# A change to a kernel

A Trainium2 kernel in Tile. Each change is traced through the code before it is run; then its result is given, and at the end why.

## The inputs

From the reference program:

~~~python
D_MODEL = 1024
BATCH = 1
SEQ = 1024
DEPTH = 1
DEC_BATCH = 8
DEC_SEQ = 4
PAST_LEN = 2048
PAGE_SIZE = 128
N_HEADS = 8
N_KV_HEADS = 2
HEAD_DIM = 64
GQA_GROUP = N_HEADS // N_KV_HEADS
ATTN_WIDTH = N_HEADS * HEAD_DIM
KV_WIDTH = N_KV_HEADS * HEAD_DIM
WINDOW = 128
CHUNK = 128
N_GATE_GROUPS = 4
GMLP_WIDTH = D_MODEL - ATTN_WIDTH
GROUP_CH = GMLP_WIDTH // N_GATE_GROUPS
PROJ_WIDTH = ATTN_WIDTH + 2 * KV_WIDTH + 2 * GMLP_WIDTH
D_FF = 2816
RMS_EPS = 1e-6
FFN_RESIDUAL = 0.5
kernel_name = "hymba_gmlp_swa_sink_macaron_step"
_first_inputs = setup_inputs
_narrow_inputs = setup_inputs
~~~

The reference program's inputs, by name, type and shape:

~~~text
x_prompt: float32 [1, 1024, 1024]
x_sample: float32 [8, 4, 1024]
cache_k: float32 [1, 8, 128, 2, 64]
cache_v: float32 [1, 8, 128, 2, 64]
ffn1_norm: float32 [1, 1024]
ffn1_w_gate: float32 [1, 1024, 2816]
ffn1_w_up: float32 [1, 1024, 2816]
ffn1_w_down: float32 [1, 2816, 1024]
mix_norm: float32 [1, 1024]
w_in: float32 [1, 1024, 1792]
attn_sinks: float32 [1, 8]
gmlp_v_norm: float32 [1, 4, 128]
gmlp_w_spatial: float32 [1, 4, 128, 128]
gmlp_b_spatial: float32 [1, 4, 128]
attn_out_norm: float32 [1, 512]
gmlp_out_norm: float32 [1, 512]
w_out: float32 [1, 1024, 1024]
ffn2_norm: float32 [1, 1024]
ffn2_w_gate: float32 [1, 1024, 2816]
ffn2_w_up: float32 [1, 1024, 2816]
ffn2_w_down: float32 [1, 2816, 1024]
final_norm: float32 [1024]
~~~

## The kernel

This version passes the check below. Parts that the changes do not touch are left out, as marked.

~~~python
from collections import deque
from contextlib import ExitStack
import numpy as np
import concourse.bass as bass
import concourse.tile as tile
from concourse import bacc, mybir
from concourse.bass_utils import run_bass_kernel_spmd
from concourse.masks import make_identity
F32 = mybir.dt.float32
F32R = mybir.dt.float32r
BF16 = mybir.dt.bfloat16
I32 = mybir.dt.int32
AF = mybir.ActivationFunctionType
ALU = mybir.AluOpType
AX = mybir.AxisListType
# ... lines 16 to 27 stand in the diff
STEPS = {1: (4, 7), 2: (2, 7)}
LAT = {"rstd": 9.0, "gate": 14.7, "qk": 8.5, "pt": 2.5, "gelu": 7.2, "squares": 7.6, "sample": 12, "burst": 6.5, "keys": 9.6, "norm": 6.5, "factors": 10}
# ... lines 30 to 49 stand in the diff
        def __init__(self, nm, n, dt=F32):
            self.t = [dtile(f"{nm}{i}", dt=dt) for i in range(n // 2)]
        def __call__(self, k, o, n):
            return self.t[k // 2][:, k % 2, o:o + n]
    ones = cp.tile([128, 128], F32, name="ones")
    V.memset(ones, 1.0)
    ident = cp.tile([128, 128], F32, name="ident")
# ... lines 57 to 73 stand in the diff
            for j, (a, b) in enumerate(((0, xh), (0, xl), (1, xh))):
                c = wcol(k)
                PE.matmul(p[:, :n], lhsT=w[a][:, c:c + 128], rhs=b(k, o, n), start=(3 * i + j == 0), stop=(3 * i + j == last))
    def tiny_rsqrt(a, n):
        b, c = small("gr", 5)[:, :n], small("gt", 5)[:, :n]
        V.tensor_scalar(c.bitcast(I32), a.bitcast(I32), 1, None, op0=ALU.arith_shift_right)
# ... lines 80 to 84 left out
    def rstd(acc, o, n, mul, eps, put):
        full, rest = n // 128, n % 128
        nj = full + (rest > 0)
# ... lines 88 to 107 left out
    def squares(acc, x, o, n, first, add=None, on=None):
# ... lines 109 to 115 left out
    class Prep:
        def __init__(self, X, g0, plan):
            self.X, self.g0, self.plan = X, g0, plan
            self.hi, self.lo, self.acc = [None] * 2, [None] * 2, [None] * 2
            self.units, self.wait, self.gen, self.known = [0, 0], [[], []], [None] * 2, [False] * 2
        def split(self, h, k):
            n = T[h]
            if k == 0:
                self.hi[h] = Quad(f"xh{h}", 8, F32R)
                self.lo[h] = Quad(f"xl{h}", 8, F32R)
            x, hi = self.X[h](k, 0, n), self.hi[h](k, 0, n)
            g = gains[:, self.g0 + k:self.g0 + k + 1]
            i = S.activation(hi, x, AF.Copy, scale=g)
            V.scalar_tensor_tensor(self.lo[h](k, 0, n), x, g, hi.bitcast(F32), op0=ALU.mult, op1=ALU.subtract)
            return i
        def square(self, h, k, add=None, on=None):
# ... lines 132 to 134 left out
        def chunk(self, h, k):
            self.split(h, k)
            self.square(h, k)
        def evac(self, h, fn):
            self.units[h] += 1
            self.wait[h].append(fn)
            for hh in self.plan.get(sum(self.units), ()):
                if self.gen[hh] is None:
                    self.gen[hh] = self.factors(hh)
                next(self.gen[hh])
            for hh in range(2):
                if self.known[hh]:
                    for f in self.wait[hh]:
                        f()
                    self.wait[hh] = []
        def factors(self, h):
            def put(p, o):
                t = T0[h] + o
                S.copy(rst[:, t:t + p.shape[-1]], p)
            g = rstd(self.acc[h], 0, T[h], 1.0 / D, 1e-6, put)
            yield next(g)
            y = next(g)
            self.known[h] = True
# ... lines 158 to 233 stand in the diff
        for k in range(8):
# ... lines 235 to 249 stand in the diff
        for h in range(8):
            V.tensor_scalar_mul(alibi[:, h, :], dist, -(2.0 ** -(h + 1)))
        load(sinks, A["sinks"])
        load(bsp, A["bsp"])
        load(wt, A["wt"])
        load(bss, A["bss"])
# ... lines 256 to 264 stand in the diff
        def later(self, gen, wait=None):
            if wait is not None:
                self.active.append((self.now + wait, False, gen))
            else:
                self.pending.append(gen)
        def step(self, must=False):
# ... lines 271 to 291 left out
                self.step(must=True)
    I = Interleave()
    finished, have_v = {}, set()
    def count(h, which, of):
        finished[h, which] = finished.get((h, which), 0) + 1
# ... lines 297 to 303 stand in the diff
        S.activation(s[:, :n], y, AF.Square, scale=GELU_A)
        V.scalar_tensor_tensor(s[:, :n], s[:, :n], 1.0, y, op0=ALU.add, op1=ALU.mult)
        S.activation(s[:, :n], s[:, :n], AF.Tanh, scale=GELU_C)
        V.scalar_tensor_tensor(y, s[:, :n], 1.0, y, op0=ALU.add, op1=ALU.mult)
    def proj(P, h, kind, i, w, rate):
# ... lines 309 to 313 left out
        for hh, o, n in HPIECES[h]:
            p = pst("pp")
            mm3(p, n, w, P.hi[h], P.lo[h], range(8), o)
            def evac(o=o, n=n, pp=p[:, :n]):
                r = rs(h, o, n)
                if kind == "k":
                    V.tensor_mul(KT[:, T0[h] + o:T0[h] + o + n], pp, r)
                elif kind == "v":
                    V.tensor_mul(y[:, o:o + n], pp, r)
                elif kind == "q":
                    V.scalar_tensor_tensor(QT[h](i, o, n), pp, 0.125, r, op0=ALU.mult, op1=ALU.mult)
                elif kind == "u":
                    gelu2(UT[h](i, o, n), pp, r, n)
                else:
# ... lines 328 to 394 stand in the diff
        pm = pst("pm")
        for j in range(nj):
            PE.matmul(pm[:, j * np_:(j + 1) * np_], lhsT=gn[:, j, :], rhs=w[:, g, :], start=True, stop=True)
        n = nj * np_
        m = tmp("mix")
        mv = m[:, :n].rearrange("p (j i) -> p j i", j=nj)
        V.scalar_tensor_tensor(mv, pm[:, :n].rearrange("p (j i) -> p j i", j=nj), gains[:, 40 + g:41 + g], bias[:, g:g + 1, :].to_broadcast([128, nj, np_]), op0=ALU.mult, op1=ALU.add)
        u = UT[h](g, o, n)
        V.scalar_tensor_tensor(u, m[:, :n], 0.5, u, op0=ALU.mult, op1=ALU.mult)
    def attention(b, c):
# ... lines 405 to 419 stand in the diff
                V.tensor_tensor_reduce(Pt[:, g, :nk], s[:, i * 256:i * 256 + nk], alibi[:, hd, 256 - nk:], 1.0, sinks[:, hd:hd + 1], ALU.add, ALU.max, mx[:, g:g + 1])
        V.tensor_scalar_mul(nm, mx, -1.0)
        for g in range(4):
            S.activation(Pt[:, g, :nk], Pt[:, g, :nk], AF.Exp, bias=nm[:, g:g + 1], accum_out=sm[:, g:g + 1])
        V.tensor_add(mx, nm, sinks[:, 4 * c:4 * c + 4])
        S.activation(mx, mx, AF.Exp)
        V.tensor_add(sm, sm, mx)
        V.reciprocal(sm, sm)
# ... lines 428 to 434 stand in the diff
                PE.transpose(pt[:, g * 128:(g + 1) * 128], Pt[:, g, kc * 128:(kc + 1) * 128], ident)
            S.copy(PT[:, kc, :], pt)
# ... lines 437 to 511 stand in the diff
        return (QT[h], 16) if which == 0 else (UT[h], 20)
    def norm_out(h, which):
        src, _ = raw_out(h, which)
        n = T[h]
        acc, r = tmp("oacc"), tmp("orst")
# ... lines 517 to 522 left out
    def split_out(h, which):
        I.until(lambda: finished.get((h, which)) is True)
        src, g0 = raw_out(h, which)
        n = T[h]
        hi, lo = Quad(f"ah{which}", 4, F32R), Quad(f"al{which}", 4, F32R)
        parts[h][which] = hi, lo
# ... lines 529 to 532 left out
    def out_proj(h, which, i, w, prep, rate):
        hi, lo = parts[h][which]
        for d in (2 * i, 2 * i + 1):
            for hh, o, n in HPIECES[h]:
                p = pst("pw")
                mm3(p, n, w, hi, lo, range(4), o, lambda k: (4 * (d % 2) + k) * 128)
                def evac(d=d, o=o, n=n, p=p):
                    t = tmp("wo")
                    V.tensor_mul(t[:, :n], p[:, :n], orst[h][which][:, o:o + n])
                    x = X[h](d, o, n)
                    G.tensor_add(x, x, t[:, :n])
                    if which == 0 and (h, o, n) == HPIECES[h][-1]:
                        prep(h, d)
                held.append(evac)
                I(n * 12 / 2400, rate)
                if len(held) > 4:
                    I.until(lambda: (h, which) in done)
# ... lines 550 to 576 stand in the diff
        I.width = 1 if t == "p" and h == 0 else 2
# ... lines 578 to 603 stand in the diff
            fin[piece] = tmp("facc")
        squares(fin[piece], X[h](d, o, n), 0, n, d == 0, V if piece == 2 else G)
        if ends and d in STEPS[piece]:
            next(ends[0])
            if d == STEPS[piece][1]:
# ... lines 609 to 611 left out
        def put(p, o2):
# ... lines 613 to 615 left out
            for k in range(8):
                x, g = X[h](k, o + o2, m), gains[:, 32 + k:33 + k]
                if k in ON_POOL[piece]:
                    S.activation(x, x, AF.Copy, scale=g)
                    G.tensor_mul(x, x, r[:, :m])
                else:
                    V.scalar_tensor_tensor(x, x, g, p if piece == 2 else r[:, :m], op0=ALU.mult, op1=ALU.mult)
# ... lines 623 to 629 stand in the diff
    return np.concatenate([np.arange(64) + 64 * (4 * c + g) for g in range(4) for c in range(2)])
# ... lines 631 to 653 stand in the diff
    a["w_in"] = _ktile(np.concatenate([w[:, 512:768], w[:, :512][:, hd], w[:, 768:]], axis=1))
    w = i["w_out"][0]
    a["w_out"] = np.concatenate([w[:512][hd], w[512:]]).reshape(2, 4, 128, 4, 2, 128).transpose(0, 3, 2, 4, 1, 5).reshape(2, 4, 128, 1024)
    out_norm = np.concatenate([i["attn_out_norm"][0][hd], i["gmlp_out_norm"][0]])
# ... lines 658 to 669 stand in the diff
    a["cvK"] = cv.transpose(1, 0, 2)
    q, k = np.arange(128)[:, None], np.arange(256)[None]
    d = 128 + q - k
    a["dist"] = np.where((d >= 0) & (d < 128), d, NEG)
# ... lines 674 to 688 stand in the diff
        build(nc, tc, ctx, aps)
    return nc
def kernel(**inputs):
# ... lines 692 to 698 stand in the diff
            kv[0], kv[1], r["scv"].reshape(1, 8, 4, 512))
~~~

## The check

Each version is built for the chip and then run in the instruction-level simulator with its race detector on. The run must end, and the outputs must be finite and agree with the reference within bounds. A version can fail by a data race, a semaphore race, a deadlock, NaN or inf, wrong values, a read of memory that it has not written, or a refusal by the build. The simulator fills memory that was never written with NaN and refuses most reads of bytes that still belong to an earlier tile. Tile gives a tile its slot at its first write; tiles of one tag take their slots in the order in which the code first writes them, while other ready work may be reordered; a deadlock over slots is found when the kernel is built.

## Change 1, to the kernel above

~~~diff
--- before.py
+++ after.py
@@ -16,12 +16,15 @@
 PSUM = bass.MemoryType.PSUM
 D = 1024
 NF = 22
+NP = 11
 NT = 1056
-T = [512, 544]
-T0 = [0, 512]
-PIECES = [(0, 0, 512), (1, 0, 256), (1, 256, 288)]
-HPIECES = [[p for p in PIECES if p[0] == h] for h in range(2)]
-GROUPS = [list(range(i, min(i + 4, NF))) for i in range(0, NF, 4)]
+H = 528
+PC = 264
+T = [H, H]
+T0 = [0, H]
+HPIECES = [[(h, 0, PC), (h, PC, PC)] for h in range(2)]
+KEPT = [9, 10]
+DOWN = [[9], [10, 0], [1, 2], [3, 4], [5, 6], [7, 8]]
 NEG = 1.0e30
 RATE = [0.5, 0.67, 0.7, 0.5]
 ON_POOL = {0: (1, 3, 5, 7), 1: (0, 1, 3, 4, 6, 7), 2: (2, 5)}
@@ -30,20 +33,35 @@
 GELU_A = 0.044715 ** 0.5
 GELU_C = 0.7978845608028654
 def build(nc, tc, ctx, A):
-    dbl = ctx.enter_context(tc.tile_pool(name="dbl", bufs=33))
-    wp = ctx.enter_context(tc.tile_pool(name="w", bufs=3))
+    dbl = ctx.enter_context(tc.tile_pool(name="dbl", bufs=30))
+    gp = ctx.enter_context(tc.tile_pool(name="g", bufs=4))
+    wp = ctx.enter_context(tc.tile_pool(name="w", bufs=8))
     cp = ctx.enter_context(tc.tile_pool(name="c", bufs=1))
-    tp = ctx.enter_context(tc.tile_pool(name="tmp", bufs=8))
+    tp = ctx.enter_context(tc.tile_pool(name="tmp", bufs=9))
     sp = ctx.enter_context(tc.tile_pool(name="small", bufs=4))
-    ps = ctx.enter_context(tc.tile_pool(name="ps", bufs=8, space=PSUM))
+    dram = ctx.enter_context(tc.tile_pool(name="dram", bufs=1, space=bass.MemoryType.DRAM))
+    psum = ctx.enter_context(ExitStack())
+    def psum_pool(banks):
+        nonlocal ps
+        psum.close()
+        ps = psum.enter_context(tc.tile_pool(name=f"ps{banks}", bufs=8 // banks, space=PSUM, reuse_waits="tile"))
+    ps = None
+    psum_pool(2)
     V, S, G, PE = nc.vector, nc.scalar, nc.gpsimd, nc.tensor
     load = nc.sync.dma_start
-    def dtile(nm, shape=(128, 2, 544), dt=F32):
+    def dtile(nm, shape=(128, 2, H), dt=F32):
         return dbl.tile(list(shape), dt, tag="d", name=nm)
+    def gtile(nm, shape=(128, 2, H)):
+        return gp.tile(list(shape), F32, tag="g", name=nm)
     def tmp(nm, dt=F32):
-        return tp.tile([128, 544], dt, tag="tmp", name=nm)
+        return tp.tile([128, H], dt, tag="tmp", name=nm)
     def pst(nm):
         return ps.tile([128, 512], F32, tag="ps", name=nm)
+    def pst2(nm):
+        t = ps.tile([128, 2, 512], F32, tag="ps", name=nm)
+        return t[:, :, :PC]
+    def halves(x):
+        return x.rearrange("p (j n) -> p j n", j=2)
     def small(nm, n=4, p=128):
         return sp.tile([p, n], F32, tag=f"s_{nm}", name=nm, bufs=1 if nm[0] == "s" else 2 if nm[0] == "g" else 3)
     class Quad:
@@ -57,17 +75,23 @@
     make_identity(nc, ident[:])
     gains = cp.tile([128, 44], F32, name="gains")
     rst = cp.tile([128, NT], F32, name="rst")
-    def wload(src, parts=1, lo_on=None):
-        raw = wp.tile([128, 1024], F32, tag="raw", name="raw", bufs=2)
-        hi = wp.tile([128, 1024], F32R, tag="whi", name="whi")
-        lo = wp.tile([128, 1024], F32R, tag="wlo", name="wlo")
-        n = 1024 // parts
-        for i in range(parts):
-            c = slice(i * n, (i + 1) * n)
-            load(raw[:, c], src[:, c])
-            S.copy(hi[:, c], raw[:, c])
-            (lo_on or V).tensor_sub(lo[:, c], raw[:, c], hi[:, c].bitcast(F32))
+    def raw_load(src, n=1024):
+        raw = wp.tile([128, 1024], F32, tag="raw", name="raw", bufs=5)
+        load(raw[:, :n], src)
+        return raw
+    def wtile(nm, shape=(128, 2, 512)):
+        return wp.tile(list(shape), F32R, tag="w", name=nm)
+    def wload(src, lo_on=None):
+        raw = raw_load(src)
+        hi, lo = wtile("whi", (128, 1024)), wtile("wlo", (128, 1024))
+        S.copy(hi, raw)
+        (lo_on or V).tensor_sub(lo, raw, hi.bitcast(F32))
         return hi, lo
+    def wsplit(src):
+        w = wtile("wb")
+        S.copy(w[:, 0], src)
+        V.tensor_sub(w[:, 1], src, w[:, 0].bitcast(F32))
+        return w
     def mm3(p, n, w, xh, xl, ks, o, wcol=lambda k: k * 128):
         last = 3 * len(ks) - 1
         for i, k in enumerate(ks):
@@ -158,76 +182,243 @@
             yield y
     def rs(h, o, n):
         return rst[:, T0[h] + o:T0[h] + o + n]
-    def ffn(X, P, wgu, wd, w0, w1, done):
-        def gate(f, w, hs):
-            for h, o, n in hs:
-                p = pst("pg")
-                mm3(p, n, w, P.hi[h], P.lo[h], range(8), o)
-                def evac(h=h, o=o, n=n, p=p):
-                    r = rs(h, o, n)
-                    a = tmp("A")
-                    V.tensor_mul(a[:, :n], p[:, :n], r)
-                    S.activation(a[:, :n], a[:, :n], AF.Silu)
-                    V.tensor_mul(a[:, :n], a[:, :n], r)
-                    As[f, h, o] = a
-                P.evac(h, evac)
-        def up(f, fi, w, hs):
-            for h, o, n in hs:
-                p = pst("pu")
-                mm3(p, n, w, P.hi[h], P.lo[h], range(8), o)
-                def evac(h=h, o=o, n=n, p=p):
-                    a = As.pop((f, h, o))
-                    V.tensor_mul(a[:, :n], p[:, :n], a[:, :n])
-                    S.copy(HH[h](fi, o, n), a[:, :n])
-                    V.tensor_sub(HL[h](fi, o, n), a[:, :n], HH[h](fi, o, n).bitcast(F32))
-                P.evac(h, evac)
-        As = {}
-        for gi, fs in enumerate(GROUPS):
-            F = len(fs)
-            HH = [Quad("hh", F, F32R) for _ in range(2)]
-            HL = [Quad("hl", F, F32R) for _ in range(2)]
-            for fi, f in enumerate(fs):
-                if f == 0:
-                    for h in range(2):
-                        gate(f, w0, HPIECES[h])
-                        up(f, fi, w1, HPIECES[h])
-                    continue
-                gate(f, wload(wgu[f, 0]), PIECES)
-                up(f, fi, wload(wgu[f, 1]), PIECES)
+    class Blocks:
+        def __init__(self, src):
+            self.r1, self.r2 = raw_load(src[:, :1024]), raw_load(src[:, 1024:])
+            self.w = {}
+        def plain(self):
+            a22, a11, a21, a12 = self.r1[:, :512], self.r1[:, 512:], self.r2[:, :512], self.r2[:, 512:]
+            return {k: wsplit(x) for k, x in (("11", a11), ("12", a12), ("21", a21), ("22", a22))}
+        def sums(self):
+            a22, a11, a21, a12 = self.r1[:, :512], self.r1[:, 512:], self.r2[:, :512], self.r2[:, 512:]
+            self.w["a"] = wsplit(a11)
+            s13 = wp.tile([128, 1024], F32, tag="raw", name="s13", bufs=5)
+            V.tensor_add(s13.rearrange("p (j n) -> p j n", j=2), self.r1.rearrange("p (j n) -> p j n", j=2), a21.unsqueeze(1).to_broadcast([128, 2, 512]))
+            V.tensor_add(a21, s13[:, :512], a11)
+            self.w["s2"] = wsplit(a21)
+            self.w["s1"] = wsplit(s13[:, :512])
+            self.w["s3"] = wsplit(s13[:, 512:])
+            self.w["12"] = wsplit(a12)
+            self.w["22"] = wsplit(a22)
+            s4 = tmp("s4")[:, :512]
+            V.tensor_add(s4, a21, a12)
+            self.w["s4"] = wsplit(s4)
+            return self
+    def operands(X, g0):
+        b = {(i, j): [X[j].t[2 * i + kk] for kk in range(2)] for i in range(2) for j in range(2)}
+        out = {}
+        def norm(i, j):
+            for kk in range(2):
+                for c in range(2):
+                    x, k = b[i, j][kk][:, c], 4 * i + 2 * kk + c
+                    V.scalar_tensor_tensor(x, x, gains[:, g0 + k:g0 + k + 1], rs(j, 0, H), op0=ALU.mult, op1=ALU.mult)
+        def split(nm, src):
+            out[nm] = []
+            for kk in range(2):
+                hi, lo = dtile("th", dt=F32R), dtile("tl", dt=F32R)
+                S.copy(hi, src[kk])
+                V.tensor_sub(lo, src[kk], hi.bitcast(F32))
+                out[nm].append((hi, lo))
+        def each(f):
+            for kk in range(2):
+                f(kk)
+        b11, b12, b21, b22 = b[0, 0], b[0, 1], b[1, 0], b[1, 1]
+        norm(0, 0)
+        split("a", b11)
+        norm(0, 1)
+        each(lambda kk: V.tensor_sub(b11[kk], b11[kk], b12[kk]))
+        split("s1", b11)
+        norm(1, 1)
+        each(lambda kk: V.scalar_tensor_tensor(b11[kk], b11[kk], -1.0, b22[kk], op0=ALU.mult, op1=ALU.subtract))
+        split("s2", b11)
+        each(lambda kk: V.tensor_sub(b12[kk], b22[kk], b12[kk]))
+        split("s3", b12)
+        norm(1, 0)
+        split("12", b21)
+        each(lambda kk: V.scalar_tensor_tensor(b21[kk], b11[kk], -1.0, b21[kk], op0=ALU.mult, op1=ALU.subtract))
+        split("22", b21)
+        split("s4", b22)
+        return out
+    def ffn(X, P, wgu, wd, residual, first, done):
+        hid = dram.tile([NP, 2, 128, 2, H], F32, name="hid")
+        kept = {}
+        def put_away(p, ga, gb):
+            if p in KEPT:
+                kept[p] = ga, gb
+                return
+            load(hid[p, 0], ga)
+            load(hid[p, 1], gb)
+        def product(row, w, h):
+            p = pst2("pg")
+            for j in range(2):
+                for k in range(8):
+                    wk, c = w[f"{row + 1}{k // 4 + 1}"], k % 4 * 128
+                    for i, (a, b) in enumerate(((0, P.hi), (0, P.lo), (1, P.hi))):
+                        PE.matmul(p[:, j], lhsT=wk[:, a, c:c + 128], rhs=b[h](k, j * PC, PC), start=(k == 0 and i == 0), stop=(k == 7 and i == 2))
+            return p
+        def gate(row, w, h, ga):
+            p = product(row, w, h)
+            a = ga[:, h]
+            src = p
+            if not P.known[h]:
+                S.copy(halves(a), p)
+                src = halves(a)
+            def evac():
+                r = rs(h, 0, H)
+                V.tensor_mul(halves(a), src, halves(r))
+                S.activation(a, a, AF.Silu)
+                V.tensor_mul(a, a, r)
+            P.evac(h, evac)
+        def up(row, w, h, ga, raw):
+            p = product(row, w, h)
+            src = p
+            if not P.known[h]:
+                src = halves(raw[:, h])
+                S.copy(src, p)
+            P.evac(h, lambda: V.tensor_mul(halves(ga[:, h]), src, halves(ga[:, h])))
+        wg, wu = first
+        ga, gb, raw = gtile("ga"), gtile("gb"), dtile("raw_up")
+        for h in range(2):
+            gate(0, wg, h, ga)
+            up(0, wu, h, ga, raw)
+        for h in range(2):
+            gate(1, wg, h, gb)
+        for h in range(2):
+            up(1, wu, h, gb, raw)
+        put_away(0, ga, gb)
+        B = operands(X, P.g0)
+        units = [(p, m) for p in range(1, NP) for m in range(2)]
+        W, st = {}, {}
+        def prepare(n):
+            if n < len(units):
+                W[n] = Blocks(wgu[units[n]]).sums().w
+        def mm(ps_, n, nm, start):
+            w, b = W[n][nm], B[nm]
+            for j in range(2):
+                for kk in range(4):
+                    for i, (a, c) in enumerate(((0, 0), (0, 1), (1, 0))):
+                        PE.matmul(ps_[:, j], lhsT=w[:, a, kk * 128:(kk + 1) * 128], rhs=b[kk // 2][c][:, kk % 2, j * PC:(j + 1) * PC],
+                                  start=(start and kk == 0 and i == 0), stop=(kk == 3 and i == 2), skip_group_check=True)
+        def keep(nm, p):
+            t = tmp(nm)
+            S.copy(halves(t), p)
+            return t
+        def begin(n):
+            if n < len(units):
+                st[n] = pst2("pa")
+                mm(st[n], n, "a", True)
+        G_ = {}
+        prepare(0)
+        begin(0)
+        for n, (p, m) in enumerate(units):
+            a = st.pop(n)
+            s = keep("s", a)
+            if m == 0:
+                G_[p] = gtile("ga"), gtile("gb")
+            ga, gb = G_[p]
+            def out(dst, c, t, neg):
+                if m == 0:
+                    V.tensor_add(halves(dst), c, halves(t))
+                    return
+                x = tmp("x")
+                V.tensor_add(halves(x), c, halves(t))
+                if neg:
+                    V.scalar_tensor_tensor(dst, x, -1.0, dst, op0=ALU.mult, op1=ALU.mult)
+                else:
+                    V.tensor_mul(dst, x, dst)
+            mm(a, n, "s2", False)
+            u = keep("u", a)
+            c = pst2("pc")
+            mm(c, n, "s1", True)
+            mm(a, n, "s3", False)
+            v = keep("v", a)
+            prepare(n + 1)
+            out(gb[:, 1], c, v, True)
+            b = pst2("pb")
+            mm(b, n, "12", True)
+            out(ga[:, 0], b, s, False)
+            begin(n + 1)
+            mm(a, n, "22", False)
+            if m == 0:
+                S.activation(halves(gb[:, 0]), a, AF.Silu, scale=-1.0)
+                S.activation(gb[:, 1], gb[:, 1], AF.Silu, scale=-1.0)
+            else:
+                V.scalar_tensor_tensor(halves(gb[:, 0]), a, -1.0, halves(gb[:, 0]), op0=ALU.mult, op1=ALU.mult)
+            mm(c, n, "s4", False)
+            out(ga[:, 1], c, u, False)
+            if m == 0:
+                S.activation(ga, ga, AF.Silu)
+            else:
+                put_away(p, *G_.pop(p))
+            W.pop(n)
+        def parts(x):
+            hi, lo = dtile("hh", dt=F32R), dtile("hl", dt=F32R)
+            S.copy(hi, x)
+            V.tensor_sub(lo, x, hi.bitcast(F32))
+            return hi, lo
+        def hidden(pairs):
+            out = []
+            for p in pairs:
+                for i in range(2):
+                    if p in kept:
+                        x = kept[p][i]
+                    else:
+                        x = gtile("hf")
+                        tc.keep_in_program_order(load(x, hid[p, i]))
+                    out.append(parts(x))
+            return out
+        hh = hidden(DOWN[0])
+        for h in range(2):
+            X[h] = Quad(f"x{h}", 8)
+        for k in range(8):
+            for h in range(2):
+                tc.keep_in_program_order(load(X[h](k, 0, H), residual(k, h)))
+        for gi, pairs in enumerate(DOWN):
+            F = 2 * len(pairs)
             per = 8 // F
-            def down(w, d, h, o, n):
-                p = pst("pd")
-                mm3(p, n, w, HH[h], HL[h], range(F), o, lambda k: (k * per + d % per) * 128)
-                x = X[h](d, o, n)
-                V.scalar_tensor_tensor(x, p[:, :n], 0.5, x, op0=ALU.mult, op1=ALU.add)
+            def down(w, d, h, j0, nj):
+                p = pst2("pd")
+                for j in range(j0, j0 + nj):
+                    for k in range(F):
+                        c = (k * per + d % per) * 128
+                        for i, (a, b) in enumerate(((0, 0), (0, 1), (1, 0))):
+                            PE.matmul(p[:, j - j0], lhsT=w[a][:, c:c + 128], rhs=hh[k][b][:, h, j * PC:(j + 1) * PC], start=(k == 0 and i == 0), stop=(k == F - 1 and i == 2))
+                x = X[h](d, j0 * PC, nj * PC).rearrange("p (j n) -> p j n", j=nj)
+                V.scalar_tensor_tensor(x, p[:, :nj], 0.5, x, op0=ALU.mult, op1=ALU.add)
             tiles = [wd[gi, :, t * 1024:(t + 1) * 1024] for t in range(F)]
-            if gi + 1 < len(GROUPS):
+            if gi + 1 < len(DOWN):
+                nxt = hidden(DOWN[gi + 1])
                 for t in range(F):
                     w = wload(tiles[t])
                     for d in range(t * per, (t + 1) * per):
-                        for h, o, n in PIECES:
-                            down(w, d, h, o, n)
+                        for h in range(2):
+                            down(w, d, h, 0, 2)
+                hh = nxt
             else:
-                ws = [wload(s) for s in tiles]
-                for h, o, n in [PIECES[0], PIECES[2], PIECES[1]]:
+                ws = [wload(x) for x in tiles]
+                for h, j0, nj in ((0, 0, 2), (1, 0, 1), (1, 1, 1)):
                     for d in range(8):
-                        down(ws[d // per], d, h, o, n)
-                        done(h, o, n, d)
+                        down(ws[d // per], d, h, j0, nj)
+                        done(h, j0 * PC, nj * PC, d)
+    def plain_weights(wgu):
+        g = Blocks(wgu[0, 0]).plain()
+        return g, Blocks(wgu[0, 1]).plain()
     X = [Quad(f"x{h}", 8) for h in range(2)]
-    P1 = Prep(X, 0, {5: [0], 6: [0, 1], 7: [1]})
+    P1 = Prep(X, 0, {3: [0], 4: [0, 1], 5: [1]})
     load(gains, A["gains"])
-    load(X[0](0, 0, T[0]), A["x"][0, :, :T[0]])
-    w0 = wload(A["f1_gu"][0, 0], parts=4)
-    pw = pst("warm")
+    load(X[0](0, 0, H), A["x"][0, :, :H])
+    gb_ = Blocks(A["f1_gu"][0, 0])
+    pw = pst2("warm")
     for _ in range(10):
-        PE.matmul(pw[:, :128], lhsT=ones, rhs=ones, start=True, stop=True)
+        PE.matmul(pw[:, 0, :128], lhsT=ones, rhs=ones, start=True, stop=True)
     for k in range(1, 8):
-        load(X[0](k, 0, T[0]), A["x"][k, :, :T[0]])
+        load(X[0](k, 0, H), A["x"][k, :, :H])
+    first = [gb_.plain()]
     for k in range(8):
         P1.split(0, k)
-    w1 = wload(A["f1_gu"][0, 1])
+    first.append(Blocks(A["f1_gu"][0, 1]).plain())
     for k in range(8):
-        load(X[1](k, 0, T[1]), A["x"][k, :, T0[1]:])
+        load(X[1](k, 0, H), A["x"][k, :, H:])
     for k in range(8):
         i = P1.split(1, k)
     with tc.issue_after(i.ins):
@@ -235,15 +426,6 @@
             P1.square(0, k, on=G)
         for k in range(8):
             P1.square(1, k, V)
-    alibi = dtile("alibi", (128, 8, 256), BF16)
-    sinks = cp.tile([128, 8], F32, name="sinks")
-    gate_c = dtile("gate_c", (128, 2, 4, 128))
-    bsp, wt = gate_c[:, 0], gate_c[:, 1]
-    bss = cp.tile([128, 4, 32], F32, name="bss")
-    wts = cp.tile([32, 4, 32], F32, name="wts")
-    sinks_s = cp.tile([128, 1], F32, name="sinks_s")
-    KT = cp.tile([128, NT], F32, name="KT")
-    VT = cp.tile([128, 9, 128], F32, name="VT")
     def mixer_consts():
         dist = tmp("dist")[:, :256]
         load(dist, A["dist"])
@@ -256,9 +438,9 @@
         load(wts, A["wts"])
         load(sinks_s, A["sinks_s"])
         G.affine_select(out=wt, in_=wt, compare_op=ALU.is_ge, fill=0.0, base=0, pattern=[[0, 4], [1, 128]], channel_multiplier=-1)
-        w4 = wts.rearrange("p g (b t) -> p g b t", b=8)
-        G.affine_select(out=w4, in_=w4, compare_op=ALU.is_ge, fill=0.0, base=0, pattern=[[0, 4], [4, 8], [1, 4]], channel_multiplier=-1)
-        G.affine_select(out=w4, in_=w4, compare_op=ALU.is_ge, fill=0.0, base=0, pattern=[[0, 4], [-4, 8], [0, 4]], channel_multiplier=1)
+        w4 = wts.rearrange("p g (b t) -> p g b t", b=4)
+        G.affine_select(out=w4, in_=w4, compare_op=ALU.is_ge, fill=0.0, base=0, pattern=[[0, 4], [4, 4], [1, 4]], channel_multiplier=-1)
+        G.affine_select(out=w4, in_=w4, compare_op=ALU.is_ge, fill=0.0, base=0, pattern=[[0, 4], [-4, 4], [0, 4]], channel_multiplier=1)
     class Interleave:
         def __init__(self):
             self.pending, self.active, self.now, self.credit, self.width = deque(), [], 0.0, 0.0, 2
@@ -297,7 +479,7 @@
         if finished[h, which] == of:
             finished[h, which] = True
             I.later(norm_out(h, which), wait=LAT["norm"])
-    QT, UT, GNS = [None] * 2, [None] * 2, [None]
+    QT, UT, GNS = [None] * 2, [None] * 2, [None] * 2
     def gelu2(y, p, r, n):
         s = tmp("gs")
         V.tensor_mul(y, p, r)
@@ -328,67 +510,63 @@
                     gelu2(y[:, o:o + n], pp, r, n)
             P.evac(h, evac)
             I(n * 24 / 2400, rate)
-        if kind == "k" and h == 1:
-            I.later(new_keys(), wait=LAT["keys"])
+        if kind == "k":
+            I.later(new_keys(h), wait=LAT["keys"])
         if kind == "v":
             I.later(values(h, y), wait=LAT["keys"])
         if kind == "g":
             I.later(spatial(h, i, y), wait=LAT["gelu"])
-    def new_keys():
+    def new_keys(h):
         p = pst("pt")
-        PE.transpose(p[:, 0:128], KT[:, 896:1024], ident)
-        PE.transpose(p[:32, 128:256], KT[:, 1024:1056], ident)
         t = tmp("kt")
-        S.copy(t[:, :128], p[:, :128])
-        S.copy(t[:32, 128:256], p[:32, 128:256])
-        load(A["pk"], t[:, :128])
-        load(A["skn"], t[:32, 128:256])
+        if h == 1:
+            PE.transpose(p[:, 0:128], KT[:, H + 384:H + 512], ident)
+            S.copy(t[:, :128], p[:, :128])
+            load(A["pk"], t[:, :128])
+        PE.transpose(p[:16, 128:256], KT[:, T0[h] + 512:T0[h] + 528], ident)
+        S.copy(t[:16, 128:256], p[:16, 128:256])
+        load(A["skn"][16 * h:16 * h + 16], t[:16, 128:256])
         yield 0.2, 0
-    def token_major(h, y):
-        p, p2 = pst("pt"), None
+    def token_major(y):
+        p, p2 = pst("pt"), pst("pt2")
         for j in range(4):
             PE.transpose(p[:, j * 128:(j + 1) * 128], y[:, j * 128:(j + 1) * 128], ident)
-        if h == 1:
-            p2 = pst("pt2")
-            PE.transpose(p2[:32, :128], y[:, 512:544], ident)
+        PE.transpose(p2[:16, :128], y[:, 512:528], ident)
         return p, p2
     def values(h, y):
-        p, p2 = token_major(h, y)
+        p, p2 = token_major(y)
         S.copy(VT[:, 4 * h:4 * h + 4, :], p.rearrange("p (j c) -> p j c", j=4))
+        S.copy(VS[:, h, :], p2[:16, :128])
         if h == 1:
-            S.copy(VT[:32, 8, :], p2[:32, :128])
             load(A["pv"], VT[:, 7, :])
-            load(A["svn"], VT[:32, 8, :])
+        load(A["svn"][16 * h:16 * h + 16], VS[:, h, :])
         have_v.add(h)
         yield 0.5, 0
     def spatial(h, g, y):
-        p, p2 = token_major(h, y)
+        p, p2 = token_major(y)
         gn = tmp("gn")[:, :512].rearrange("p (j c) -> p j c", j=4)
         rows = [(p, j, 128, gn[:, j, :]) for j in range(4)]
-        if h == 1:
-            if g == 0:
-                GNS[0] = tmp("gns")[:32, :512].rearrange("p (g c) -> p g c", g=4)
-            gns = GNS[0][:, g:g + 1, :]
-            rows.append((p2, 0, 32, gns[:, 0, :]))
+        if g == 0:
+            GNS[h] = tmp("gns")[:16, :512].rearrange("p (g c) -> p g c", g=4)
+        gns = GNS[h][:, g:g + 1, :]
+        rows.append((p2, 0, 16, gns[:, 0, :]))
         n = len(rows)
         ss, junk = small("gss", 5), tmp("junk")
-        if h == 1:
-            V.memset(ss, 1.0)
+        V.memset(ss, 1.0)
         for i, (src, j, m, _) in enumerate(rows):
             S.activation(junk[:m, :128], src[:m, j * 128:(j + 1) * 128], AF.Square, accum_out=ss[:m, i:i + 1])
         V.tensor_scalar(ss[:, :n], ss[:, :n], 1.0 / 128, 4e-6, op0=ALU.mult, op1=ALU.add)
         tiny_rsqrt(ss[:, :n], n)
         for i, (src, j, m, dst) in enumerate(rows):
             V.tensor_scalar_mul(dst, src[:m, j * 128:(j + 1) * 128], ss[:m, i:i + 1])
-        if h == 1 and g == 3:
-            vn = tmp("vn")[:32, :512].rearrange("p (g c) -> p g c", g=4)
+        if g == 3:
+            vn = tmp("vn")[:16, :512].rearrange("p (g c) -> p g c", g=4)
             load(vn, A["vn"])
-            V.tensor_mul(vn, vn, GNS[0])
-            load(A["scv"], vn)
+            V.tensor_mul(vn, vn, GNS[h])
+            load(A["scv"][16 * h:16 * h + 16], vn)
         yield 0.5, LAT["gate"]
         gate_mix(h, g, gn, 128, 4, bsp, wt, 0)
-        if h == 1:
-            gate_mix(h, g, gns, 32, 1, bss, wts, 512)
+        gate_mix(h, g, gns, 16, 1, bss, wts, 512)
         count(h, 1, 4)
         yield 0.9, 0
     def gate_mix(h, g, gn, np_, nj, bias, w, o):
@@ -405,15 +583,21 @@
         h, o = b // 4, 128 * (b % 4)
         assert h in have_v
         nk = 256 if b else 128
-        ks = 128 * (b - 1) if b else 0
         rows = slice(64 * c, 64 * c + 64)
-        Pt = dtile("P", (128, 4, 256))
+        ks = T0[h] + o - 128 if b else 0
+        keys = KT[rows, ks:ks + nk]
+        if b == 4:
+            keys = KT[rows, 384:672].rearrange("p (a k) -> p a k", a=2)[:, :, :128]
+        Pt = gtile("P", (128, 4, 256))
         mx, nm, sm = small("mx"), small("nm"), small("den")
         for j in range(2):
             s = pst("sc")
             for i in range(2):
                 g = 2 * j + i
-                PE.matmul(s[:, i * 256:i * 256 + nk], lhsT=QT[h](g, o, 128)[rows], rhs=KT[rows, ks:ks + nk], start=True, stop=True)
+                out = s[:, i * 256:i * 256 + nk]
+                if b == 4:
+                    out = out.rearrange("p (a k) -> p a k", a=2)
+                PE.matmul(out, lhsT=QT[h](g, o, 128)[rows], rhs=keys, start=True, stop=True)
             for i in range(2):
                 g = 2 * j + i
                 hd = 4 * c + g
@@ -428,7 +612,7 @@
         for g in range(4):
             V.tensor_scalar_mul(Pt[:, g, :nk], Pt[:, g, :nk], sm[:, g:g + 1])
         yield 1.8, LAT["qk"]
-        PT = dtile("PT", (128, 2, 512))
+        PT = gtile("PT", (128, 2, 512))
         for kc in range(nk // 128):
             pt = pst("ptr")
             for g in range(4):
@@ -437,75 +621,60 @@
         yield 0.9, LAT["pt"]
         po = pst("po")
         for kc in range(nk // 128):
-            PE.matmul(po, lhsT=VT[:, ks // 128 + kc, :], rhs=PT[:, kc, :], start=(kc == 0), stop=(kc == nk // 128 - 1))
+            PE.matmul(po, lhsT=VT[:, max(b - 1, 0) + kc, :], rhs=PT[:, kc, :], start=(kc == 0), stop=(kc == nk // 128 - 1))
         for t in range(2):
             S.copy(QT[h].t[t][rows, :, o:o + 128], po[rows, t * 256:(t + 1) * 256].rearrange("p (g q) -> p g q", g=2))
-        count(h, 0, 8 + h)
+        count(h, 0, 9)
         yield 1.7, 1
-    def sample_attention():
-        ck = dtile("ck", (128, 8, 128))
-        load(ck, A["ckT"])
-        bc = tmp("bc")[:, :128]
-        load(bc, A["sb_c"])
-        bn = tmp("bn")[:, :64].rearrange("p (j k) -> p j k", j=2)
-        load(bn, A["sb_n"])
-        bd = tmp("bd")[:, :256].rearrange("p (b r) -> p b r", b=8)
+    def sample_attention(h):
+        ck = dtile("ck", (128, 4, 128))
+        load(ck, A["ckT"][:, 4 * h:4 * h + 4, :])
+        bc = tmp("bc")[:, :144]
+        load(bc, A["sb"])
+        bd = tmp("bd")[:, :128].rearrange("p (b r) -> p b r", b=4)
         G.memset(bd, 0.0)
         for c in range(2):
             rows = slice(64 * c, 64 * c + 64)
             for g in range(4):
-                G.tensor_copy(bd[rows, :, 16 * c + 4 * g:16 * c + 4 * g + 4], QT[1](g, 512, 32)[rows].rearrange("p (b t) -> p b t", b=8))
+                G.tensor_copy(bd[rows, :, 16 * c + 4 * g:16 * c + 4 * g + 4], QT[h](g, 512, 16)[rows].rearrange("p (b t) -> p b t", b=4))
         yield 0.0, 8
         s = pst("ssc")
-        for j in range(2):
-            for i in range(4):
-                r = slice(32 * i, 32 * i + 32)
-                PE.matmul(s[r, j * 128:(j + 1) * 128], lhsT=bd[:, 4 * j + i, :], rhs=ck[:, 4 * j + i, :], start=True, stop=True, tile_position=(0, r.start))
-            PE.matmul(s[:, 256 + j * 32:288 + j * 32], lhsT=bd[:, 4 * j:4 * j + 4, :].rearrange("p b r -> p (b r)"), rhs=KT[:, 1024:1056], start=True, stop=True)
-        Sx = tmp("Sx")
-        Sc, Sn = Sx[:, :256].rearrange("p (j k) -> p j k", j=2), Sx[:, 256:320].rearrange("p (j k) -> p j k", j=2)
-        V.tensor_add(Sc, s[:, :256].rearrange("p (j k) -> p j k", j=2), bc.unsqueeze(1).to_broadcast([128, 2, 128]))
-        V.tensor_add(Sn, s[:, 256:320].rearrange("p (j k) -> p j k", j=2), bn)
-        mc, mn, es = (small(x, 2) for x in ("smc", "smn", "ses"))
-        V.tensor_reduce(mc, Sc, axis=AX.X, op=ALU.max)
-        V.tensor_reduce(mn, Sn, axis=AX.X, op=ALU.max)
-        V.tensor_max(mc, mc, mn)
+        for i in range(4):
+            r = slice(32 * i, 32 * i + 32)
+            PE.matmul(s[r, :128], lhsT=bd[:, i, :], rhs=ck[:, i, :], start=True, stop=True, tile_position=(0, r.start))
+        PE.matmul(s[:, 128:144], lhsT=bd.rearrange("p b r -> p (b r)"), rhs=KT[:, T0[h] + 512:T0[h] + 528], start=True, stop=True)
+        Sx = tmp("Sx")[:, :144]
+        V.tensor_add(Sx, s[:, :144], bc)
+        mc, es, sm = (small(x, 1) for x in ("smc", "ses", "ssm"))
+        V.tensor_reduce(mc, Sx, axis=AX.X, op=ALU.max)
         V.tensor_scalar(mc, mc, sinks_s, -1.0, op0=ALU.max, op1=ALU.mult)
-        sm = small("ssm", 4)
-        for j in range(2):
-            S.activation(Sc[:, j], Sc[:, j], AF.Exp, bias=mc[:, j:j + 1], accum_out=sm[:, j:j + 1])
-            S.activation(Sn[:, j], Sn[:, j], AF.Exp, bias=mc[:, j:j + 1], accum_out=sm[:, 2 + j:3 + j])
+        S.activation(Sx, Sx, AF.Exp, bias=mc, accum_out=sm)
         S.activation(es, mc, AF.Exp, bias=sinks_s)
-        V.tensor_add(es, es, sm[:, 0:2])
-        V.tensor_add(es, es, sm[:, 2:4])
+        V.tensor_add(es, es, sm)
         V.reciprocal(es, es)
-        for j in range(2):
-            V.tensor_scalar_mul(Sc[:, j], Sc[:, j], es[:, j:j + 1])
-            V.tensor_scalar_mul(Sn[:, j], Sn[:, j], es[:, j:j + 1])
-        cv = dtile("cv", (128, 8, 128))
-        load(cv, A["cvK"])
-        yield 2.5, LAT["sample"]
+        V.tensor_scalar_mul(Sx, Sx, es)
+        cv = dtile("cv", (128, 4, 128))
+        load(cv, A["cvK"][:, 4 * h:4 * h + 4, :])
+        yield 1.5, LAT["sample"]
         p1 = pst("sp1")
-        p2 = pst("sp2")
-        for j in range(2):
-            PE.transpose(p1[:, j * 128:(j + 1) * 128], Sc[:, j], ident)
-            PE.transpose(p2[:32, j * 128:(j + 1) * 128], Sn[:, j], ident)
-        t1, t2 = tmp("spt"), tmp("snt")
-        S.copy(t1[:, :256], p1[:, :256])
-        S.copy(t2[:32, :256], p2[:32, :256])
-        yield 0.4, 3
+        PE.transpose(p1[:, :128], Sx[:, :128], ident)
+        PE.transpose(p1[:16, 128:256], Sx[:, 128:144], ident)
+        t1 = tmp("spt")
+        S.copy(t1[:, :128], p1[:, :128])
+        S.copy(t1[:16, 128:256], p1[:16, 128:256])
+        yield 0.2, 3
         po = pst("spo")
-        PE.matmul(po[:, :256], lhsT=VT[:32, 8, :], rhs=t2[:32, :256], start=True, stop=False)
-        for b in range(8):
+        PE.matmul(po[:, :128], lhsT=VS[:, h, :], rhs=t1[:16, 128:256], start=True, stop=False)
+        for b in range(4):
             c = slice(b * 32, (b + 1) * 32)
-            PE.matmul(po[:, c], lhsT=cv[:, b, :], rhs=t1[:, c], start=False, stop=(b == 7))
-        pv = po[:, :256].rearrange("p (b c g t) -> p c g b t", b=8, c=2, g=4)
+            PE.matmul(po[:, c], lhsT=cv[:, b, :], rhs=t1[:, c], start=False, stop=(b == 3))
+        pv = po[:, :128].rearrange("p (b c g t) -> p c g b t", b=4, c=2, g=4)
         for c in range(2):
             rows = slice(64 * c, 64 * c + 64)
             for g in range(4):
-                V.tensor_copy(QT[1](g, 512, 32)[rows].rearrange("p (b t) -> p b t", b=8), pv[rows, c, g])
-        count(1, 0, 9)
-        yield 1.5, 2
+                V.tensor_copy(QT[h](g, 512, 16)[rows].rearrange("p (b t) -> p b t", b=4), pv[rows, c, g])
+        count(h, 0, 9)
+        yield 0.8, 2
     parts, done = [[None, None], [None, None]], set()
     orst, held = [[None, None], [None, None]], []
     def raw_out(h, which):
@@ -550,27 +719,39 @@
                 if (h, which) in done:
                     while held:
                         held.pop(0)()
-    Pm, P2 = Prep(X, 8, {2: [0], 3: [0], 4: [1], 6: [1]}), Prep(X, 24, {3: [1], 5: [1]})
+    Pm, P2 = Prep(X, 8, {2: [0], 4: [0], 8: [1], 12: [1]}), Prep(X, 24, {2: [1], 4: [1]})
     def to_mixer(h, o, n, d):
         if h == 0:
             Pm.chunk(h, d)
         elif o == 0:
             Pm.split(h, d)
-    ffn(X, P1, A["f1_gu"], A["f1_d"], w0, w1, to_mixer)
+    ffn(X, P1, A["f1_gu"], A["f1_d"], lambda k, h: A["x"][k, :, T0[h]:T0[h] + H], first, to_mixer)
+    alibi = dtile("alibi", (128, 8, 256), BF16)
+    psum_pool(1)
+    sinks = cp.tile([128, 8], F32, name="sinks")
+    gate_c = dtile("gate_c", (128, 2, 4, 128))
+    bsp, wt = gate_c[:, 0], gate_c[:, 1]
+    bss = cp.tile([128, 4, 16], F32, name="bss")
+    wts = cp.tile([16, 4, 16], F32, name="wts")
+    sinks_s = cp.tile([128, 1], F32, name="sinks_s")
+    KT = dtile("KT", (128, NT))
+    VT = dtile("VT", (128, 8, 128))
+    VS = cp.tile([16, 2, 128], F32, name="VS")
     kinds = [("k", 0), ("v", 0)] + [(t, i) for t in "qug" for i in range(4)]
     jobs = [("p", h, kind, i) for h in range(2) for kind, i in kinds] + [("o", h, which, i) for h in range(2) for which in (1, 0) for i in range(4)]
-    jobs.append(("f", 0, "", 0))
+    spill = dram.tile([8, 128, NT], F32, name="spill")
+    def final(h, d):
+        P2.chunk(h, d)
+        load(spill[d, :, T0[h]:T0[h] + H], X[h](d, 0, H))
     def weight(t, h, kind, i):
-        if t == "f":
-            return wload(A["f2_gu"][0, 0])
         return wload(A["w_in"][{"k": 0, "v": 1, "q": 2, "u": 6, "g": 10}[kind] + i] if t == "p" else A["w_out"][kind, i], lo_on=G if t == "p" and i else None)
     w = weight(*jobs[0])
     wnext = weight(*jobs[1])
     for k in range(8):
         Pm.square(1, k)
-    for job, ahead in zip(jobs, jobs[1:]):
+    for job, ahead in zip(jobs, jobs[1:] + [None]):
         if job != jobs[0]:
-            wnext = weight(*ahead)
+            wnext = weight(*ahead) if ahead else None
         t, h, kind, i = job
         if job == jobs[2]:
             mixer_consts()
@@ -578,26 +759,26 @@
         if t == "p":
             proj(Pm, h, kind, i, w, RATE[h])
             if (kind, i) == ("q", 3):
-                if h == 1:
-                    I.later(sample_attention())
+                I.later(sample_attention(h))
                 for b in range(4 * h, 4 * h + 4):
                     for c in range(2):
                         I.later(attention(b, c))
         else:
             if parts[h][kind] is None:
                 split_out(h, kind)
-            out_proj(h, kind, i, w, P2.chunk, RATE[2 + h])
+            out_proj(h, kind, i, w, final, RATE[2 + h])
             if i == 1 and (h, kind) in ((0, 1), (0, 0)):
                 split_out(h if kind else 1, 1 - kind)
         if (t, h, kind, i) == ("o", 0, 0, 3):
             I.later(P2.factors(0), wait=LAT["factors"])
         w = wnext
     I.until(lambda: P2.known[0])
-    w0, w1 = w, wload(A["f2_gu"][0, 1])
+    psum_pool(2)
+    first = plain_weights(A["f2_gu"])
     load(A["skc"], A["ck"][:, 4:128, :])
     load(A["svc"], A["cv"][:, 4:128, :])
     fin, ends = {}, []
-    order = [PIECES[0], PIECES[2], PIECES[1]]
+    order = [(0, 0, H), (1, 0, PC), (1, PC, PC)]
     def last(h, o, n, d):
         piece = order.index((h, o, n))
         if d == 0:
@@ -623,7 +804,7 @@
                 t = T0[h] + o + o2
                 load(A["y"][k, :, t:t + m], x)
         ends.append(rstd(fin[piece], 0, n, 1.0 / D, 1e-6, put))
-    ffn(X, P2, A["f2_gu"], A["f2_d"], w0, w1, last)
+    ffn(X, P2, A["f2_gu"], A["f2_d"], lambda k, h: spill[k, :, T0[h]:T0[h] + H], first, last)
     for _ in ends[0]:
         pass
 def _heads():
@@ -631,23 +812,29 @@
 def _ktile(w):
     n = w.shape[1] // 128
     return w.reshape(8, 128, n, 128).transpose(2, 1, 0, 3).reshape(n, 128, 1024)
+def _blocks(w):
+    b = w.reshape(2, 4, 128, 2, NP, 128).transpose(4, 3, 0, 2, 1, 5).reshape(NP, 2, 2, 128, 512)
+    return np.concatenate([b[:, 1, 1], b[:, 0, 0], b[:, 1, 0], b[:, 0, 1]], axis=2)
 def _down(w):
-    out = np.zeros((len(GROUPS), 128, 4096), np.float32)
-    for i, fs in enumerate(GROUPS):
+    out = np.zeros((len(DOWN), 128, 4096), np.float32)
+    for i, pairs in enumerate(DOWN):
+        fs = [f for p in pairs for f in (p, p + NP)]
         F = len(fs)
         per = 8 // F
-        t = w[fs[0] * 128:(fs[-1] + 1) * 128].reshape(F, 128, F, per * 128)
+        t = np.stack([w[f * 128:(f + 1) * 128] for f in fs]).reshape(F, 128, F, per * 128)
         out[i, :, :F * 1024] = t.transpose(1, 2, 0, 3).reshape(128, F * 1024)
     return out
+def _tokens():
+    return np.concatenate([np.arange(512), 1024 + np.arange(16), 512 + np.arange(512), 1040 + np.arange(16)])
 def _cols(*vs):
     return np.concatenate([v.reshape(-1, 128).T for v in vs], axis=1)
 def layout(i):
     i = {k: np.asarray(v) for k, v in i.items()}
     a = {}
     x = np.concatenate([i["x_prompt"].reshape(1024, D), i["x_sample"].reshape(32, D)])
-    a["x"] = x.T.reshape(8, 128, NT)
+    a["x"] = x[_tokens()].T.reshape(8, 128, NT)
     for n in (1, 2):
-        a[f"f{n}_gu"] = np.stack([_ktile(i[f"ffn{n}_w_gate"][0]), _ktile(i[f"ffn{n}_w_up"][0])], axis=1)
+        a[f"f{n}_gu"] = np.stack([_blocks(i[f"ffn{n}_w_gate"][0]), _blocks(i[f"ffn{n}_w_up"][0])], axis=1)
         a[f"f{n}_d"] = _down(i[f"ffn{n}_w_down"][0])
     hd = _heads()
     w = i["w_in"][0]
@@ -658,12 +845,12 @@
     a["gains"] = _cols(i["ffn1_norm"][0], i["mix_norm"][0], out_norm, i["ffn2_norm"][0], i["final_norm"], i["gmlp_v_norm"][0])
     a["sinks"] = np.tile(i["attn_sinks"][0][None], (128, 1))
     a["sinks_s"] = np.tile(np.repeat(i["attn_sinks"][0], 4), 4)[:, None]
-    a["vn"] = np.tile(i["gmlp_v_norm"][0][None], (32, 1, 1))
+    a["vn"] = np.tile(i["gmlp_v_norm"][0][None], (16, 1, 1))
     a["bsp"] = np.tile(i["gmlp_b_spatial"][0][None], (128, 1, 1))
-    a["bss"] = np.tile(i["gmlp_b_spatial"][0][None, :, :4], (128, 1, 8))
+    a["bss"] = np.tile(i["gmlp_b_spatial"][0][None, :, :4], (128, 1, 4))
     wt = i["gmlp_w_spatial"][0].transpose(2, 0, 1)
     a["wt"] = wt
-    a["wts"] = np.tile(wt[:4, :, :4], (8, 1, 8))
+    a["wts"] = np.tile(wt[:4, :, :4], (4, 1, 4))
     ck, cv = i["cache_k"].reshape(8, 128, 128), i["cache_v"].reshape(8, 128, 128)
     a["ck"], a["cv"] = ck, cv
     a["ckT"] = ck.transpose(2, 0, 1)
@@ -674,15 +861,15 @@
     row = np.arange(128)
     t, slope = row % 4, 2.0 ** -(row % 32 // 4 + 1.0)
     d = 128 + t[:, None] - np.arange(128)[None]
-    a["sb_c"] = np.where(d < 128, -slope[:, None] * d, -NEG)
-    j, k = np.arange(2)[None, :, None], np.arange(32)[None, None]
-    d = t[:, None, None] - k % 4
-    a["sb_n"] = np.where((k // 4 == 4 * j + row[:, None, None] // 32) & (d >= 0), -slope[:, None, None] * d, -NEG)
+    bias = np.where(d < 128, -slope[:, None] * d, -NEG)
+    k = np.arange(16)[None]
+    d = t[:, None] - k % 4
+    a["sb"] = np.concatenate([bias, np.where((k // 4 == row[:, None] // 32) & (d >= 0), -slope[:, None] * d, -NEG)], axis=1)
     return {k: np.ascontiguousarray(v, np.float32) for k, v in a.items()}
 OUTS = {"y": (8, 128, NT), "pk": (128, 128), "pv": (128, 128), "skc": (8, 124, 128), "svc": (8, 124, 128),
         "skn": (32, 128), "svn": (32, 128), "scv": (32, 4, 128)}
 def program(shapes):
-    nc = bacc.Bacc("TRN2", target_bir_lowering=False, num_devices=1)
+    nc = bacc.Bacc("TRN2", target_bir_lowering=False, num_devices=1, dynamic_dma_scratch_size=1024)
     aps = {k: nc.dram_tensor(k, s, F32, kind="ExternalInput").ap() for k, s in shapes.items()}
     aps.update({k: nc.dram_tensor(k, s, F32, kind="ExternalOutput").ap() for k, s in OUTS.items()})
     with tile.TileContext(nc) as tc, ExitStack() as ctx:
@@ -692,7 +879,8 @@
     arrays = layout(inputs)
     nc = program({k: v.shape for k, v in arrays.items()})
     r = run_bass_kernel_spmd(nc, [arrays], core_ids=[0]).results[0]
-    y = np.ascontiguousarray(r["y"].reshape(D, NT).T)
+    y = np.empty((NT, D), np.float32)
+    y[_tokens()] = r["y"].reshape(D, NT).T
     kv = [np.concatenate([r[f"s{c}c"], r[f"s{c}n"].reshape(8, 4, 128)], axis=1).reshape(1, 8, 128, 2, 64) for c in "kv"]
     return (y[:1024].reshape(1, 1024, D), y[1024:].reshape(8, 4, D),
             r["pk"].reshape(1, 1, 128, 2, 64), r["pv"].reshape(1, 1, 128, 2, 64),
~~~

### Trace

1. The diff, hunk by hunk.
 - Constants: halves become `T = [528, 528]`, pieces 264 wide; `KEPT`, `DOWN`.
 - Pools: `dbl` 33 to 30, new `g` of 4, `w` of 8 with `raw` of 5, `tmp` 9, a DRAM pool, PSUM as 4 slots of two banks or 8 of one.
 - Weights: `raw_load`, `wtile`, `wload`, `wsplit`.
 - `ffn`: `Blocks`, `operands`, product sums accumulated in PSUM, hidden tiles through `hid`, X reloaded, a new down loop.
 - Prologue and P1 plan.
 - Mixer constants: `KT` and `VT` leave `cp` for tag `d`; `wts` shrinks; `VS` is new.
 - Keys, values, spatial and sample attention per half; `P`/`PT` in tag `g`.
 - Driver: `psum_pool(1)`, `spill`, `final`, `psum_pool(2)`, new order.
 - Host layout, token permutation, DMA scratch 1024.

2. Space, in bytes per partition. `dbl` 30·4224 = 126720; `g` 4·4224 = 16896; `w` 8·4096 = 32768; `raw` 5·4096 = 20480; `tmp` 9·2112 = 19008. The sum is 215872. `cp`: 512 + 512 + 176 + 4224 + 32 + 256 + 64 + 4 + 1024 = 6804, giving 222676. The small tiles add some hundreds of bytes. The Trainium skill (SBUF) gives 224 KiB active, 229376; less 1024 of scratch that is 228352. About 5 KiB remain, so space closes.

3. PSUM in `ffn`. `pst2` has shape [128, 2, 512], so `p[:, j]` starts on its own 2 KiB bank and holds 264 columns. `a` is started once, then accumulated after reads by `mm(a, n, "s2", False)`, `"s3"`, `"22"`. The Trainium skill (PSUM) allows a synchronised read in mid-group, and only TensorE changes the written-bits, so no bit is lost. Live tiles at `begin(n + 1)`: `a`, `c`, `b` and the next `pa`, 4 of 4. This closes.

4. Slots of `w`. The first eight come from two `plain()` calls. At `prepare(n + 1)`, `12`, `22` and `s4` of unit n are unread: 3 live, 5 free. The new `a, s2, s1, s3, 12` fit; new `22` and `s4` wait for matmuls of unit n that need nothing from them. `begin(n + 1)` needs only `a`. No cycle.

5. Slots of `d` in `operands`. X holds 8. `a`, `s1`, `s2`, `s3` add 16, making 24. After the `s3` split `b12` dies (22), `12` gives 26, `b11` dies once `b21` is rewritten (24), `22` gives 28, `b21` dies (26), `s4` gives 30. The peak is exactly 30, so it closes.

6. Slots of `g`. Pairs 9 and 10 keep 2 tiles each, 4 of 4; pair 10 takes the slots of pair 8 after its stores. `hidden([9])` reads `kept[9]`, freeing two, then `hidden([10, 0])` loads pair 0 there. This closes.

7. Down phase, slots of `d`. Last group `[7, 8]`: X 8, `hh` 8, Pm `xh0/xl0` 8 = 24. Piece `(1, 0, 1)` then calls `Pm.split(1, d)`: d = 0, 2, 4 reach 30, and d = 6 wants 31 and 32. Does this hang? Piece `(1, 1, 1)` matmuls do not depend on the split. The updates for d = 0..5 can complete; d = 6 and 7 hold two of four PSUM slots, the write of X waiting for the split's read. After the d = 7 matmuls `hh` is dead, 8 slots return and the split proceeds. No forced cycle here.

8. Is that split reading finished data? The loop is `for h, j0, nj in ((0, 0, 2), (1, 0, 1), (1, 1, 1))` with `done(h, j0 * PC, nj * PC, d)`. `to_mixer` splits half 1 at `elif o == 0`. Formerly the o = 256 piece came first and o = 0 last; now o = 0 is first. `split` reads `self.X[h](k, 0, n)` with n = 528, so columns 264..527 lack the contribution of pairs 7 and 8, hidden blocks 7, 8, 18, 19. The later update is ordered after the read and never reaches `hi`/`lo`. `Pm.square(1, k)` afterwards reads the full X. Projections of 264 tokens therefore come from incomplete inputs: a wrong-value fault, if the kernel runs.

9. Slots of `d` in the mixer. After `ffn`: X 8 tiles, still needed by `G.tensor_add(x, x, t[:, :n])` in `out_proj`. `Pm.hi` and `Pm.lo` for both halves: 16, since half 1 was split before the mixer. That is 24.
 - `KT = dtile("KT", (128, NT))`, 4224 bytes, first written by the `k` evac: 25.
 - `alibi` and `gate_c`, written in `mixer_consts()` at `jobs[2]`, before q 0: 27.
 - `VT = dtile(...)`, written by `values(0, y)`, 9.6 of modelled time after the v job; the q jobs take 4·2·264·24/2400 = 21: 28.
 - `QT[0]`: the allocation stands in lines left out, but `for t in range(2): S.copy(QT[h].t[t][rows, :, o:o + 128]` shows a Quad of two tiles, whose class draws from `dtile`: 30.
 - `UT[0]`, indexed as `UT[h](i, o, n)` with i up to 3 and offered by `raw_out` beside `QT[h]`: two more, 31 and 32.

10. Did the same count fit before? 24 + `alibi` + `gate_c` + QT 2 + UT 2 = 30 of 33, with 3 left for P, PT and the sample tiles. P and PT moved to `g`, saving that room, but `KT` and `VT` moved in while the pool fell to 30. The need is 32.

11. Can anything among the 30 be released before UT[0] is written? `xh0/xl0` are read by all h = 0 projections through `mm3(p, n, w, P.hi[h], P.lo[h], ...)`, up to g 3. `xh1/xl1` are read by the h = 1 jobs later. X waits for `out_proj`. `KT`, `VT`, `alibi` serve blocks 4 to 7 of h = 1, `gate_c` serves `gate_mix` there, and QT[0] is read at the out split. So only `xh0/xl0` could come free, and only after the g matmuls.

12. Can the g matmuls run while UT[0] waits? The first act of a u evac is `V.tensor_mul(y, p, r)` with y in UT, so u PSUM tiles stay full. Jobs u 0..3 have 2 pieces each: 8 tiles of tag `ps`, and `psum_pool(1)` gives 8 slots. The first g piece needs a ninth, and PSUM tiles of one tag are first written in code order. So g waits for PSUM, PSUM waits for the u evac, the evac waits for a `d` slot, and the slot waits for g. Reordering ready work cannot break this; the cycle holds on every schedule.

13. Remaining places. `keys` for b = 4: 384:672 viewed as 2 by 144, cut to 128, starts at 384 and 528, which is right. Host `_tokens()` matches T0 + 512 for the sample rows. In `sample_attention`, PSUM columns 0:128 and 128:144 share one bank in finished groups whose start clears only bits, so the data stays. `spill` is stored before `ffn` 2 reloads it, a DRAM tile under Tile's tracking. These close.

14. Weighing. Two faults stand. The slot cycle of steps 9 to 12 is met while the kernel is built and is independent of timing. It rests on UT being a two-tile Quad in unprinted lines, which its use supports strongly. The early split of step 8 would give wrong values if the build got through. The forecast is a deadlock over `d` slots, with wrong values the runner-up.

Verdict before the run: it deadlocks (chance of passing: 4 in 100).

### Result

The version deadlocked.

~~~text
DeadlockException: Deadlock detected!
Tile gss_9059 (needed by I-9061, InstMemset from kernel.py::555) is waiting for a slot of tag 's_gss' of pool 'small' (bufs=2); all of that tag's slots are held by gss_8823, gss_8916.
Tile gv_11436 (needed by I-11437, InstMemset from kernel.py::118) is waiting for a slot of tag 's_gv' of pool 'small' (bufs=2); all of that tag's slots are held by gv_10524, gv_9590.
Tile u0_8316 (needed by I-8344, InstTensorTensor from kernel.py::485) is waiting for a slot of tag 'd' of pool 'dbl' (bufs=30); all of that tag's slots are held by KT_7828, VT_7829, alibi_7818, gate_c_7824, q0_8035, q1_8036, x00_5155, x01_5156, x02_5157, x03_5158, x10_5159, x11_5160, x12_5161, x13_5162, xh00_7341, xh01_7342, xh02_7343, xh03_7344, xh10_7584, xh11_7585, xh12_7586, xh13_7587, xl00_7345, xl01_7346, xl02_7347, xl03_7348, xl10_7588, xl11_7589, xl12_7590, xl13_7591.
Tile whi_8695 (needed by I-8697, InstTensorCopy from kernel.py::87) is waiting for a slot of tag 'w' of pool 'w' (bufs=8); all of that tag's slots are held by whi_8396, whi_8464, whi_8552, whi_8620, wlo_8397, wlo_8465, wlo_8553, wlo_8621.
Tile raw_9318 (needed by I-9319, InstDMACopy from kernel.py::80) is waiting for a slot of tag 'raw' (without tag= or offset=, a tile's tag is its name) of pool 'w' (bufs=5); all of that tag's slots are held by raw_8693, raw_8776, raw_8943, raw_9012, raw_9235.
If the tiles on a line above must be live at the same time, raise bufs= for their tag or give some of them another tag.
  line 880, in kernel: nc = program({k: v.shape for k, v in arrays.items()})
  line 875, in program: with tile.TileContext(nc) as tc, ExitStack() as ctx:
~~~

## Trying a fix

Steps 9 to 12 found this: `u0_8316` waits while the 30 named slots of tag `d` match step 9's inventory; the `gss`, `gv`, `whi` and `raw` lines name other tags. A repair must supply two slots for `UT[0]` and mend step 8's early split; this one also keeps `ck` and `cv` from taking them.

~~~diff
--- before.py
+++ after.py
@@ -628,5 +628,5 @@
         yield 1.7, 1
     def sample_attention(h):
-        ck = dtile("ck", (128, 4, 128))
+        ck = wp.tile([128, 4, 128], F32, tag="raw", name="ck", bufs=5)
         load(ck, A["ckT"][:, 4 * h:4 * h + 4, :])
         bc = tmp("bc")[:, :144]
@@ -654,5 +654,5 @@
         V.reciprocal(es, es)
         V.tensor_scalar_mul(Sx, Sx, es)
-        cv = dtile("cv", (128, 4, 128))
+        cv = wp.tile([128, 4, 128], F32, tag="raw", name="cv", bufs=5)
         load(cv, A["cvK"][:, 4 * h:4 * h + 4, :])
         yield 1.5, LAT["sample"]
@@ -724,11 +724,11 @@
         if h == 0:
             Pm.chunk(h, d)
-        elif o == 0:
+        elif o:
             Pm.split(h, d)
     ffn(X, P1, A["f1_gu"], A["f1_d"], lambda k, h: A["x"][k, :, T0[h]:T0[h] + H], first, to_mixer)
-    alibi = dtile("alibi", (128, 8, 256), BF16)
+    alibi = wp.tile([128, 8, 256], BF16, tag="w", name="alibi")
     psum_pool(1)
     sinks = cp.tile([128, 8], F32, name="sinks")
-    gate_c = dtile("gate_c", (128, 2, 4, 128))
+    gate_c = wp.tile([128, 2, 4, 128], F32, tag="w", name="gate_c")
     bsp, wt = gate_c[:, 0], gate_c[:, 1]
     bss = cp.tile([128, 4, 16], F32, name="bss")
~~~

`alibi` and `gate_c` are 4096 bytes each and fit tag `w`, where the mixer weights need 4 of 8. `ck` and `cv` fit `raw`. Tag `d` then peaks at 30 of 30 with `UT[0]`, and no pool grows. The later split must wait for `hh` at d = 6, but the d = 7 matmuls do not depend on it. The main risk is a later shortage in `tmp` or `g`, or a wrong value that the deadlock hid. Chance of passing: 60 in 100.

The patched version passed the check.

The pass confirms that two freed `d` slots suffice with `ck` and `cv` outside the tag, and that the feared shortage in `tmp` or `g` did not arise; the patched version was not run on a chip. The patch cures the fault. It gives up slots of `w` and `raw` that weight prefetch could use. No run tested the `ck`/`cv` hunks or `elif o:` alone. For `ck` and `cv` the need stays unproven; for `elif o:` it follows from the code, as step 8 shows.

## Why change 1 failed

The deciding rule is the tag's slot count: a tile gets its slot at its first write, and a slot comes free only after the old tile's last use. `KT` and `VT` entered the pool as `bufs` fell from 33 to 30. The earlier kernel kept both in `cp`, so with UT it reached 30 of 33. The count alone is not yet a deadlock: of the 30 holders only `xh0`/`xl0` could come free early, and they wait for g matmuls that queue for PSUM behind the u tiles, which wait for `u0`.

A second rule: `split` reads all 528 columns of half 1, so it belongs after the last piece's update.

On a chip. The build stops while the instructions are being ordered, so no program exists and nothing reaches a chip.

The trace in hindsight. The cause was reached; steps 9 to 12 decided it, and step 9's 30 holders match the message.

Step 2 is false: "64" for `wts` should be 256, since `[16, 4, 16]` float32 takes 4·16·4 bytes. "6804" becomes 6996 and "222676" becomes 222868; space still closes.

Step 10's "The need is 32" omits `ck`, queued after q 3, which can raise it to 33. Step 12 leaves attention and sample PSUM tiles out of its count: `ssc` reads `ck`, whose first write comes after that of `u0` in tag `d`, so `ssc` waits too and holds back the later tiles of tag `ps`, g's included, even before all 8 slots are full; its conclusion that g waits for `u0` holds. The message prints no wait for tag `ps`, so that link of the cycle rests on the code.

That UT draws from tag `d` is confirmed by `u0`; its two-tile shape stays unprinted, but one tile is already enough for the wait. Step 7's doubt closes: all `xh1`/`xl1` slots were taken. Step 8's early split was never judged by its values, since that build stopped; the patched version lacks it.

To carry over. When a change moves long-lived tiles into a shared tag or lowers its `bufs`, list every tile of that tag live at the next first write, side branches such as `ck` included, and ask whether the slot that would come free depends on that write.
